# A change to a kernel

A Trainium2 kernel in Tile for eight cores. Each change is traced through the code before it is run; then its result is given, and at the end why.

## The reference

~~~python
import math
import jax, jax.numpy as jnp
from jax import lax
import numpy as np
D_MODEL = 1024
BATCH = 1
SEQ = 1024
DEPTH = 1
N_META = 16
CONV_WIDTH = 3
D_CONV = D_MODEL
CONV_GROUPS = 16
SB_HEAD_DIM = 64
SB_HEADS = 16
D_ATTN = SB_HEADS * SB_HEAD_DIM
N_BRANCH = 2
D_IN = 3 * D_CONV + 3 * D_ATTN + N_BRANCH * D_MODEL
D_FF = 2816
Q_BLOCK = 128
RMS_EPS = 1e-6
kernel_name = "hybrid_shortconv_stickbreaking_convffn_block"
def rms_norm(x, g):
    xf = x.astype(jnp.float32)
    y = xf * lax.rsqrt(jnp.mean(xf * xf, axis=-1, keepdims=True) + RMS_EPS)
    return (y * g.astype(jnp.float32)).astype(x.dtype)
def causal_dwconv(x, w):
    k, c = w.shape
    return lax.conv_general_dilated(
        x, w.reshape(k, 1, c).astype(x.dtype),
        window_strides=(1,), padding=[(k - 1, 0)],
        dimension_numbers=("NWC", "WIO", "NWC"),
        feature_group_count=c)
def stick_breaking_attention(q, k, v):
    seq_len = q.shape[1]
    scale = 1.0 / math.sqrt(q.shape[-1])
    bounds = [(0, N_META)] + [(s, min(s + Q_BLOCK, seq_len))
                              for s in range(N_META, seq_len, Q_BLOCK)]
    outs = []
    for q0, q1 in bounds:
        qb = q[:, q0:q1]
        kb = k[:, :q1]
        vb = v[:, :q1].astype(jnp.float32)
        z = jnp.einsum("bqhd,bkhd->bhqk", qb, kb,
                       preferred_element_type=jnp.float32) * scale
        t_idx = jnp.arange(q0, q1)[:, None]
        s_idx = jnp.arange(q1)[None, :]
        causal = s_idx < t_idx
        log_beta = jax.nn.log_sigmoid(z)
        log_fail = jnp.where(causal, log_beta - z, 0.0)
        survive = lax.cumsum(log_fail, axis=3, reverse=True) - log_fail
        a = jnp.where(causal, jnp.exp(log_beta + survive), 0.0)
        o = jnp.einsum("bhqk,bkhd->bqhd", a, vb)
        outs.append(o.astype(v.dtype))
    return jnp.concatenate(outs, axis=1)
def hybrid_mixer(xn, w_in, conv_w_mix, w_proj_conv, w_proj_attn, b_gate, w_out):
    bsz, seq_len, _ = xn.shape
    h = xn @ w_in
    splits = np.cumsum([D_CONV, D_CONV, D_CONV, D_ATTN, D_ATTN, D_ATTN, D_MODEL])
    b_c, c_c, h_c, q, k, v, g_conv, g_attn = jnp.split(h, list(splits), axis=-1)
    y_conv = b_c * causal_dwconv(c_c * h_c, conv_w_mix)
    branch_conv = y_conv @ w_proj_conv
    hd = (bsz, seq_len, SB_HEADS, SB_HEAD_DIM)
    o = stick_breaking_attention(q.reshape(hd), k.reshape(hd), v.reshape(hd))
    branch_attn = o.reshape(bsz, seq_len, D_ATTN) @ w_proj_attn
    gate_conv = jax.nn.sigmoid(g_conv + b_gate[0])
    gate_attn = jax.nn.sigmoid(g_attn + b_gate[1])
    merged = gate_conv * branch_conv + gate_attn * branch_attn
    return merged @ w_out
def conv_gated_mlp(xn, w_up_gate, conv_w_ffn, w_down):
    u, g = jnp.split(xn @ w_up_gate, 2, axis=-1)
    u = causal_dwconv(u, conv_w_ffn)
    return (jax.nn.gelu(u) * g) @ w_down
def setup_float32(seed: int = 0) -> dict:
    key = jax.random.key(0)
    ks = jax.random.split(key, 16)
    f32 = jnp.float32
    def normal(k, shape, scale):
        return jax.random.normal(k, shape, f32) * scale
    def gain(k):
        return 1.0 + normal(k, (DEPTH, D_MODEL), 0.05)
    return {
        "x": normal(ks[0], (BATCH, SEQ, D_MODEL), 1.0),
        "meta_tokens": normal(ks[1], (N_META, D_MODEL), 1.0),
        "g_pre_mix": gain(ks[2]),
        "w_in": normal(ks[3], (DEPTH, D_MODEL, D_IN), D_MODEL ** -0.5),
        "conv_w_mix": normal(ks[4], (DEPTH, CONV_WIDTH, D_CONV), CONV_WIDTH ** -0.5),
        "w_proj_conv": normal(ks[5], (DEPTH, D_CONV, D_MODEL), D_CONV ** -0.5),
        "w_proj_attn": normal(ks[6], (DEPTH, D_ATTN, D_MODEL), D_ATTN ** -0.5),
        "b_gate": normal(ks[7], (DEPTH, N_BRANCH, D_MODEL), 0.02),
        "w_out": normal(ks[8], (DEPTH, D_MODEL, D_MODEL), D_MODEL ** -0.5),
        "g_post_mix": gain(ks[9]),
        "g_pre_ffn": gain(ks[10]),
        "w_up_gate": normal(ks[11], (DEPTH, D_MODEL, 2 * D_FF), D_MODEL ** -0.5),
        "conv_w_ffn": normal(ks[12], (DEPTH, CONV_WIDTH, D_FF), CONV_WIDTH ** -0.5),
        "w_down": normal(ks[13], (DEPTH, D_FF, D_MODEL), D_FF ** -0.5),
        "g_post_ffn": gain(ks[14]),
    }
def reference_float32(x, meta_tokens, g_pre_mix, w_in, conv_w_mix, w_proj_conv, w_proj_attn,
              b_gate, w_out, g_post_mix, g_pre_ffn, w_up_gate, conv_w_ffn, w_down,
              g_post_ffn):
    bsz = x.shape[0]
    meta = jnp.broadcast_to(meta_tokens[None].astype(x.dtype), (bsz, N_META, D_MODEL))
    h = jnp.concatenate([meta, x], axis=1)
    for layer in range(DEPTH):
        mix = hybrid_mixer(rms_norm(h, g_pre_mix[layer]), w_in[layer], conv_w_mix[layer],
                           w_proj_conv[layer], w_proj_attn[layer], b_gate[layer],
                           w_out[layer])
        h = h + rms_norm(mix, g_post_mix[layer])
        ffn = conv_gated_mlp(rms_norm(h, g_pre_ffn[layer]), w_up_gate[layer],
                             conv_w_ffn[layer], w_down[layer])
        h = h + rms_norm(ffn, g_post_ffn[layer])
    return h[:, N_META:, :]
_drawn_inputs = setup_float32
def setup_float32(seed=0):
    import zlib
    import numpy as np
    out = dict(_drawn_inputs(seed))
    spreads = {}
    factors = {'b_gate': 8.0}
    for name, (base, spread) in spreads.items():
        noise = np.random.default_rng([zlib.crc32(name.encode()), seed]).standard_normal(out[name].shape)
        drawn = base * np.exp(spread * noise) if base else spread * noise
        out[name] = __import__('jax').numpy.asarray(drawn.astype(out[name].dtype))
    for name, factor in factors.items():
        out[name] = (out[name] * factor).astype(out[name].dtype)
    return out
def setup_inputs():
    return {k: jnp.asarray(v).astype(jnp.bfloat16) for k, v in setup_float32(0).items()}
def reference(**inputs):
    out = reference_float32(**{k: v.astype(jnp.float32) for k, v in inputs.items()})
    return jax.tree.map(lambda v: v.astype(jnp.bfloat16), out)
~~~

## The kernel

This version passes the check below.

~~~python
from concourse import mybir
import concourse.bass as bass
from concourse.replica_groups import get_cc_xor_peer_info
bf = mybir.dt.bfloat16
f16 = mybir.dt.float16
f32 = mybir.dt.float32
AF = mybir.ActivationFunctionType
ALU = mybir.AluOpType
ET = mybir.EngineType
GROUPS = [list(range(8))]
EPS = 1e-6
ALL8 = ("core_a", "core_b", "hbm")
def input_shard_spec():
    return {
        "x": (None, ALL8, None),
        "conv_w_mix": (None, None, ALL8),
        "conv_w_ffn": (None, None, ALL8),
    }
class Filler:
    def __init__(self, *gens):
        self.gens = list(gens)
        self.done = 0
    def upto(self, cols):
        self.run(cols - self.done)
    def add(self, g):
        self.gens.append(g)
    def run(self, cols):
        while cols > 0 and self.gens:
            n = next(self.gens[0], None)
            if n is None:
                self.gens.pop(0)
            else:
                cols -= n
                self.done += n
    def drain(self):
        self.run(1 << 60)
class Part:
    def __init__(self, T, half, off, rows, gout):
        self.half, self.off, self.rows, self.gout = half, off, rows, gout
        self.ways = 128 // rows
        self.cols = 1024 // self.ways
        nm = f"{half}_{off}"
        self.hrow = T([128, self.cols], bf, "hrow" + nm)
        self.s = T([128, 3], f32, "sf" + nm)
def kernel(tc, ins, outs):
    nc = tc.nc
    with tc.sbuf_pool(name="sb", bufs=1) as sb, tc.sbuf_pool(name="wk", bufs=2) as wk, tc.psum_pool(
        name="pp", bufs=2
    ) as pp:
        with tc.manual_schedule(engines={ET.PE, ET.DVE, ET.Activation, ET.SP}):
            body(tc, nc, ins, outs[0], sb, wk, pp)
def body(tc, nc, ins, out, sb, wk, pp):
    sy, sc, ve, po, pe = nc.sync, nc.scalar, nc.vector, nc.gpsimd, nc.tensor
    SYNC = mybir.DependencyInfo(mybir.DependencyClass.Sync, mybir.DependencyReason.DATA)
    def T(shape, dt, name, tag=None):
        return sb.tile(shape, dt, name=name, tag=tag or name)
    def after(ins_, dep):
        tc.add_manual_dep(ins_.ins, dep.ins.name, SYNC, reason="load order")
    def colsT(ap):
        return ap.rearrange("(k p) n -> p k n", p=128)
    xr = T([128, 1024], bf, "xr", "s4")
    mr = T([16, 1024], bf, "mr", "s3")
    vr = T([52, 128], bf, "vr")
    po.memset(vr[:], 0.0)
    sy.dma_start(out=xr[:], in_=ins["x"][0])
    sy.dma_start(out=mr[:], in_=ins["meta_tokens"][:, :])
    sy.dma_start(out=vr[0:8, :], in_=ins["g_pre_mix"][0].rearrange("(k p) -> k p", p=128))
    pid_s = sy.partition_id()
    pid_v = ve.partition_id()
    w_in = ins["w_in"][0]
    w6 = T([128, 6, 8, 128], bf, "w6", "w6")
    wq, wk_, wv, wb, wc, wh = (w6[:, i] for i in range(6))
    def win_cols(w, off):
        return sy.dma_start(out=w, in_=colsT(w_in[:, bass.ds(pid_s * 128 + off, 128)]))
    win_cols(wq, 3072)
    win_cols(wk_, 4096)
    for r0, s in ((8, "g_post_mix"), (16, "g_pre_ffn")):
        sy.dma_start(out=vr[r0 : r0 + 8, :], in_=ins[s][0].rearrange("(k p) -> k p", p=128))
    sy.dma_start(out=vr[40:43, :], in_=ins["conv_w_mix"][0])
    for m in range(3):
        n = min(128, 352 - 128 * m)
        sy.dma_start(out=vr[43 + 3 * m : 46 + 3 * m, :n], in_=ins["conv_w_ffn"][0][:, 128 * m : 128 * m + n])
    sy.dma_start(out=vr[24:40, :], in_=ins["b_gate"][0].rearrange("b (k p) -> (b k) p", p=128))
    idb = T([128, 128], bf, "idb")
    epsc = T([128, 1], f32, "epsc")
    po.memset(epsc[:], EPS)
    po.memset(idb[:], 0.0)
    po.affine_select(
        out=idb[:], in_=idb[:], pattern=[[-1, 128]], compare_op=ALU.not_equal, fill=1.0, base=0, channel_multiplier=1
    )
    dmy = T([128, 1], f32, "dmy")
    def preload(func):
        sc.activation(out=dmy[:], in_=epsc[:], func=func)
    preload(AF.Sqrt)
    junk = T([128, 1024], bf, "junk", "s2")
    xnT = T([128, 8, 1040], bf, "xnT", "xnT")
    xo = T([128, 8, 130], bf, "xo")
    xT = T([128, 8, 130], bf, "xT")
    hall = T([128, 9, 16], bf, "hall")
    xh = T([128, 16], bf, "xh")
    xs = T([128, 1024], bf, "xs", "s0")
    ms = T([16, 1024], bf, "ms", "s1")
    ss = T([128, 4], f32, "ss")
    vec = T([128, 52], f32, "vec")
    vec1 = T([128, 8], f32, "vec1")
    sc.activation(out=junk[:, 0:512], in_=xr[:, 0:512], func=AF.Square, accum_out=ss[:, 0:1])
    ve.scalar_tensor_tensor(
        out=junk[:, 512:1024],
        in0=xr[:, 512:1024],
        scalar=1.0,
        in1=xr[:, 512:1024],
        op0=ALU.mult,
        op1=ALU.mult,
        accum_out=ss[:, 1:2],
    )
    pv1 = pp.tile([128, 8], bf, name="pv1", tag="O")
    pe.transpose(pv1[:], vr[0:8, :], idb[0:8, 0:8])
    ve.tensor_scalar(out=ss[:, 1:2], in0=ss[:, 1:2], scalar1=1.0 / 1024, scalar2=EPS, op0=ALU.mult, op1=ALU.add)
    sc.activation(out=ss[:, 2:3], in_=ss[:, 0:1], func=AF.Sqrt, scale=1.0 / 1024, bias=ss[:, 1:2])
    ve.tensor_copy(vec1[:], pv1[:])
    ve.reciprocal(out=ss[:, 2:3], in_=ss[:, 2:3])
    for h in range(2):
        c = slice(512 * h, 512 * h + 512)
        ve.tensor_scalar(out=xs[:, c], in0=xr[:, c], scalar1=ss[:, 2:3], scalar2=None, op0=ALU.mult)
    tps = []
    for g in range(2):
        tp = pp.tile([128, 4, 128], bf, name="tp", tag="A")
        tps.append(tp)
        for k in range(4):
            c = 512 * g + 128 * k
            pe.transpose(tp[:, k, :], xs[:, c : c + 128], idb[:])
    sm = T([16, 2], f32, "sm")
    sc.activation(out=junk[:16, :], in_=mr[:, :], func=AF.Square, accum_out=sm[:, 0:1])
    sc.activation(out=sm[:, 1:2], in_=sm[:, 0:1], func=AF.Sqrt, scale=1.0 / 1024, bias=epsc[:16, :])
    preload(AF.Sigmoid)
    evac = []
    for k in range(0, 8, 2):
        evac.append(
            ve.tensor_tensor(
                out=xo[:, k : k + 2, 2:130],
                in0=tps[k // 4][:, k % 4 : k % 4 + 2, :],
                in1=vec1[:, k : k + 2].unsqueeze(2).broadcast_to([128, 2, 128]),
                op=ALU.mult,
            )
        )
    ve.reciprocal(out=sm[:, 1:2], in_=sm[:, 1:2])
    ve.tensor_scalar(out=ms[:], in0=mr[:], scalar1=sm[:, 1:2], scalar2=None, op0=ALU.mult)
    tm = pp.tile([128, 8, 16], bf, name="tm", tag="P")
    for k in range(8):
        pe.transpose(tm[:, k, :], ms[0:16, 128 * k : 128 * k + 128], idb[0:16, 0:16])
    ve.tensor_tensor(out=xnT[:, :, 0:16], in0=tm[:], in1=vec1[:].unsqueeze(2).broadcast_to([128, 8, 16]), op=ALU.mult)
    queue = []
    def load(fn):
        d = fn()
        if queue:
            if len(queue) >= 3:
                after(d, queue[-3])
        queue.append(d)
    lq = []
    def plan(fn):
        lq.append(fn)
    def pump(n):
        for _ in range(min(n, len(lq))):
            queue.append(lq.pop(0)())
    first = win_cols(wv, 5120)
    after(first, evac[3])
    queue.append(first)
    load(lambda: win_cols(wc, 1024))
    load(lambda: win_cols(wh, 2048))
    load(lambda: win_cols(wb, 0))
    wg = [T([128, 4, 2048], bf, f"wg{i}", f"big{i}") for i in range(2)]
    for i in range(2):
        for k in range(4):
            r0 = 512 * i + 128 * k
            load(lambda: sy.dma_start(out=wg[i][:, k, :], in_=w_in[r0 : r0 + 128, 6144:8192]))
    wpc = T([128, 8, 1024], bf, "wpc", "w1")
    wpa = T([128, 8, 1024], bf, "wpa", "w2")
    wo = T([128, 8, 1024], bf, "wo", "w3")
    for w, s in ((wpc, "w_proj_conv"), (wpa, "w_proj_attn"), (wo, "w_out")):
        for k in range(0, 8, 2):
            plan(lambda w=w, s=s, k=k: sy.dma_start(out=w[:, k : k + 2, :], in_=colsT(ins[s][0][128 * k : 128 * k + 256, :])))
    gout = {n: T([128, 8 * n], bf, f"gout{n}") for n in (64, 32)}
    for n, g in gout.items():
        for h in range(128 // n):
            plan(
                lambda g=g, n=n, h=h: sy.dma_start(
                    out=g[n * h : n * h + n, :],
                    in_=ins["g_post_ffn"][0:1, 8 * n * h : 8 * n * h + 8 * n].partition_broadcast(n),
                )
            )
    wdr = ins["w_down"][0].rearrange("(R q) n -> q R n", q=352)
    wd = [None] * 3
    def load_wd(m, tag):
        wd[m] = T([128, 8, 1024], bf, f"wd{m}", tag)
        n = min(128, 352 - 128 * m)
        for g in range(4):
            load(
                lambda: sy.dma_start(
                    out=wd[m][:n, 2 * g : 2 * g + 2, :], in_=wdr[128 * m : 128 * m + n, 2 * g : 2 * g + 2, :]
                )
            )
    y_all = T([128, 8, 130], bf, "y_all")
    o_all = T([128, 8, 130], bf, "o_all")
    with tc.collective(replica_groups=GROUPS, shared_outs=[xnT[:, :, 16:1040], hall[:, 1:9, :]], sems=5) as cc:
        for i in range(4):
            cc.remote_dma_broadcast_einops(
                xnT[:, 2 * i : 2 * i + 2, 16:1040],
                xo[:, 2 * i : 2 * i + 2, 2:130],
                remote_sem=cc.sems[i],
                repeat="R p k t -> S p k (R t)",
            )
        for i in range(4):
            cc.wait_inc(cc.sems[i], 16, acquire=[xnT[:, 2 * i : 2 * i + 2, 16:1040]])
        ones = T([128, 128], bf, "ones")
        po.memset(ones[:], 1.0)
        msk = T([128, 128], f32, "msk")
        po.memset(msk[:], 1.0)
        po.affine_select(
            out=msk[:], in_=msk[:], pattern=[[1, 128]], compare_op=ALU.is_ge, fill=0.0, base=0, channel_multiplier=-1
        )
        qT = T([128, 1040], f16, "qT")
        kT = T([128, 1040], f16, "kT")
        v = T([128, 9, 128], bf, "v")
        po.memset(v[:, 8, :], 0.0)
        pairm = {n: T([128, 128], f32, f"pairm{n}") for n in (64, 32)}
        for n, t in pairm.items():
            for t0 in range(0, 128, n):
                po.memset(t[t0 : t0 + n], 0.0)
                po.affine_select(
                    out=t[t0 : t0 + n],
                    in_=t[t0 : t0 + n],
                    pattern=[[0, 128 // n], [-1, n]],
                    compare_op=ALU.not_equal,
                    fill=1.0,
                    base=0,
                    channel_multiplier=1,
                )
        tr = pp.tile([128, 8, 128], bf, name="tr", tag="A")
        for k in range(8):
            pe.transpose(tr[:, k, :], xr[:, 128 * k : 128 * k + 128], idb[:])
        ve.tensor_copy(xT[:, :, 2:130], tr[:])
        tm2 = pp.tile([128, 8, 16], bf, name="tm2", tag="P")
        for k in range(8):
            pe.transpose(tm2[:, k, :], mr[0:16, 128 * k : 128 * k + 128], idb[0:16, 0:16])
        ve.tensor_copy(hall[:, 0, :].rearrange("p (k t) -> p k t", k=8), tm2[:, :, 14:16])
        ve.tensor_copy(xh[:].rearrange("p (k t) -> p k t", k=8), xT[:, :, 128:130])
        cc.remote_dma_broadcast_einops(hall[:, 1:9, :], xh[:], remote_sem=cc.sems[4], repeat="R p m -> S p R m")
        cc.wait_inc(cc.sems[4], 16, acquire=[hall[:, 1:9, :]])
    pq = pp.tile([128, 2, 512], f32, name="pq", tag="A")
    pk = pp.tile([128, 2, 512], f32, name="pk", tag="A")
    pqk = pp.tile([128, 2, 16], f32, name="pqk", tag="P")
    for k in range(8):
        for t in (0, 1):
            for w, p in ((wk_, pk), (wq, pq)):
                c0 = 16 + 512 * t
                pe.matmul(p[:, t, :], w[:, k, :], xnT[:, k, c0 : c0 + 512], start=(k == 0), stop=(k == 7))
    for i, w in enumerate((wq, wk_)):
        for k in range(8):
            pe.matmul(pqk[:, i, :], w[:, k, :], xnT[:, k, 0:16], start=(k == 0), stop=(k == 7))
    for t in (0, 1):
        c0 = 16 + 512 * t
        sc.copy(out=kT[:, c0 : c0 + 512], in_=pk[:, t, :])
        ve.tensor_copy(qT[:, 528 - 512 * t : 1040 - 512 * t], pq[:, 1 - t, :])
        if t == 0:
            ve.tensor_copy(kT[:, 0:16], pqk[:, 1, :])
            ve.tensor_copy(qT[:, 0:16], pqk[:, 0, :])
    pv2 = pp.tile([128, 52], bf, name="pv2", tag="O")
    pe.transpose(pv2[:], vr[:, :], idb[0:52, 0:52])
    ve.tensor_copy(vec[:], pv2[:])
    cwm32 = vec[:, 40:43]
    cwf32 = vec[:, 43:52].rearrange("p (m j) -> p m j", m=3)
    c_sb = T([128, 1040], bf, "c_sb", "s0")
    chp = T([128, 1042], bf, "chp", "s1")
    y1 = T([128, 1040], bf, "y1", "s2")
    ysrc = T([128, 1040], bf, "ysrc", "s3")
    h_sb = T([128, 1040], bf, "h_sb", "s5")
    b_sb = T([128, 1040], bf, "b_sb", "s6")
    TT = [(0, 512), (512, 512), (1024, 16)]
    def v_work():
        for g in (1, 0, 2):
            pv = pp.tile([128, 4, 128], f32, name="pv", tag="P")
            for b in range(4 * g, min(4 * g + 4, 9)):
                m, c0 = (128, 16 + 128 * b) if b < 8 else (16, 0)
                for k in range(8):
                    pe.matmul(
                        pv[:m, b - 4 * g, :],
                        xnT[:, k, c0 : c0 + m],
                        wv[:, k, :],
                        start=(k == 0),
                        stop=(k == 7),
                    )
                    if k % 4 == 3:
                        yield 512
            if g < 2:
                sc.copy(out=v[:, 4 * g : 4 * g + 4, :], in_=pv[:])
            else:
                sc.copy(out=v[0:16, 8, :], in_=pv[0:16, 0, :])
    def proj(w, t0, n, p):
        for k in range(8):
            pe.matmul(p[:, :n], w[:, k, :], xnT[:, k, t0 : t0 + n], start=(k == 0), stop=(k == 7))
            yield n
    later = []
    def flush_later():
        while later:
            later.pop(0)()
    def conv_taps():
        ve.tensor_tensor(out=chp[:, 2:1042], in0=c_sb[:], in1=h_sb[:], op=ALU.mult)
        ve.tensor_scalar(out=y1[:], in0=chp[:, 2:1042], scalar1=cwm32[:, 2:3], scalar2=None, op0=ALU.mult)
    def conv_tap(j):
        ve.scalar_tensor_tensor(
            out=y1[:],
            in0=chp[:, j : j + 1040],
            scalar=cwm32[:, j : j + 1],
            in1=y1[:],
            op0=ALU.mult,
            op1=ALU.add,
        )
    def conv_done():
        ve.tensor_tensor(out=ysrc[:], in0=b_sb[:], in1=y1[:], op=ALU.mult)
    def conv_work():
        ve.memset(chp[:, 0:2], 0.0)
        for w, dst in ((wc, c_sb), (wh, h_sb), (wb, b_sb)):
            for t0, n in TT:
                p = pp.tile([128, 512], f32, name="pj", tag="P")
                yield from proj(w, t0, n, p)
                sc.copy(out=dst[:, t0 : t0 + n], in_=p[:, :n])
            if w is wh:
                later.append(conv_taps)
                later.append(lambda: conv_tap(1))
                later.append(lambda: conv_tap(0))
        later.append(conv_done)
    ve.tensor_copy(
        xT[:, :, 0:2].unsqueeze(1),
        hall[:, bass.ds(pid_v, 1), :].rearrange("p o (k t) -> p o k t", k=8),
    )
    ve.tensor_copy(xo[:, :, 0:2], xnT[:, :, bass.ds(pid_v * 128 + 14, 2)])
    HALF = [(0, 66), (66, 64)]
    gt = [T([128, 16, n], bf, f"gt{i}") for i, (_, n) in enumerate(HALF)]
    hT = [T([128, 8, n], bf, f"hT{i}") for i, (_, n) in enumerate(HALF)]
    junk2 = T([128, 512], bf, "junk2")
    PARTS = [Part(T, 0, 0, 64, gout[64]), Part(T, 1, 0, 32, gout[32]), Part(T, 1, 32, 32, gout[32])]
    rr = [[T([128, n], f32, f"r{i}{j}") for j in range(2)] for i, (_, n) in enumerate(HALF)]
    def gates(i):
        c0, n = HALF[i]
        for m0 in range(0, 16, 4):
            p = pp.tile([128, 4, n], f32, name="pg", tag="P")
            for m in range(m0, m0 + 4):
                c = slice(128 * m, 128 * m + 128)
                for k in range(8):
                    pe.matmul(
                        p[:, m - m0, :], wg[k // 4][:, k % 4, c], xo[:, k, c0 : c0 + n], start=(k == 0), stop=(k == 7)
                    )
                yield 8 * n
            for m in range(m0, m0 + 4):
                sc.activation(out=gt[i][:, m, :], in_=p[:, m - m0, :], func=AF.Sigmoid, bias=vec[:, 24 + m : 25 + m])
    def two_banks(i):
        p = pp.tile([128, 2, 512], f32, name="pw", tag="A")
        n = HALF[i][1]
        return p[:, :, 0 : 4 * n].rearrange("p g (m t) -> p g m t", m=4)
    def square(w, src, c0, n, p):
        for m in range(8):
            for k in range(8):
                pe.matmul(
                    p[:, m // 4, m % 4, :],
                    w[:, k, 128 * m : 128 * m + 128],
                    src[:, k, c0 : c0 + n],
                    start=(k == 0),
                    stop=(k == 7),
                )
            yield 8 * n
    def g4(ap):
        return ap.rearrange("p (g m) t -> p g m t", g=2)
    def conv_mm(i, p):
        yield from square(wpc, y_all, *HALF[i], p)
    def conv_ev(i, p):
        for g in range(2):
            s = slice(4 * g, 4 * g + 4)
            ve.tensor_tensor(out=t1[i][:, s, :], in0=gt[i][:, s, :], in1=p[:, g], op=ALU.mult)
    def attn_mm(i, p):
        yield from square(wpa, o_all, *HALF[i], p)
    def attn_ev(i, p):
        for g in range(2):
            s = slice(4 * g, 4 * g + 4)
            s8 = slice(8 + 4 * g, 12 + 4 * g)
            ve.tensor_tensor(out=t2[i][:, s, :], in0=gt[i][:, s8, :], in1=p[:, g], op=ALU.mult)
            ve.tensor_tensor(out=mg[i][:, s, :], in0=t1[i][:, s, :], in1=t2[i][:, s, :], op=ALU.add)
    def out_mm(i, p):
        yield from square(wo, mg[i], 0, HALF[i][1], p)
    def out_ev(i, p):
        n = HALF[i][1]
        for g in range(2):
            s = slice(4 * g, 4 * g + 4)
            sc.activation(out=sq[i][:, s, :], in_=p[:, g], func=AF.Square)
            ve.tensor_tensor(
                out=mx[i][:, s, :],
                in0=p[:, g],
                in1=vec[:, 8:16][:, s].unsqueeze(2).broadcast_to([128, 4, n]),
                op=ALU.mult,
            )
    def norm_sum(i, j):
        n = HALF[i][1]
        ps = pp.tile([128, 66], f32, name="ps", tag="O")
        for k in range(8):
            pe.matmul(ps[:, :n], ones[:], sq[i][:, k, :], start=(k == 0), stop=(k == 7))
        r = rr[i][j]
        sc.activation(out=r[:], in_=ps[:, :n], func=AF.Sqrt, scale=1.0 / 1024, bias=epsc[:])
        ve.reciprocal(out=r[:], in_=r[:])
        return r[:].unsqueeze(1).broadcast_to([128, 8, n])
    def norm_res(i):
        c0, n = HALF[i]
        r = norm_sum(i, 0)
        ve.tensor_tensor(out=hT[i][:], in0=mx[i], in1=r, op=ALU.mult)
        ve.tensor_tensor(out=hT[i][:], in0=hT[i][:], in1=xT[:, :, c0 : c0 + n], op=ALU.add)
        sc.activation(out=sq[i], in_=hT[i][:], func=AF.Square)
    def norm_x2(i):
        n = HALF[i][1]
        r = norm_sum(i, 1)
        for g in range(2):
            s = slice(4 * g, 4 * g + 4)
            ve.tensor_tensor(
                out=x2[i][:, s, :],
                in0=hT[i][:, s, :],
                in1=rr[i][1][:].unsqueeze(1).broadcast_to([128, 4, n]),
                op=ALU.mult,
            )
    def rows(i):
        for p in PARTS:
            if p.half != i:
                continue
            ph = pp.tile([128, p.cols], bf, name="ph", tag="O")
            q = 8 // p.ways
            for k in range(8):
                pe.transpose(
                    ph[p.rows * (k // q) : p.rows * (k // q) + p.rows, 128 * (k % q) : 128 * (k % q) + 128],
                    hT[i][:, k, p.off + HALF[i][1] - 64 : p.off + HALF[i][1] - 64 + p.rows],
                    idb[:],
                )
            ve.tensor_copy(p.hrow[:], ph[:])
    osrc = T([128, 1040], bf, "osrc", "s4")
    ORDER = [7, 6, 5, 4, 3, 2, 1, 0, 8]
    fs, as_ = {}, {}
    def span(i):
        return (16 + 128 * i, 128, 144 + 128 * i) if i < 8 else (0, 16, 16)
    fbufs = [T([128, 2, 1041], f32, f"fbuf{j}", f"f{j}") for j in range(2)]
    zs = {}
    def scores(i):
        q0, m, n = span(i)
        x = max(0, n - 1024)
        pz = [pp.tile([128, 1024], f32, name=f"pz{h}", tag="A") for h in range(2)]
        px = [pp.tile([128, 16], f32, name=f"px{h}", tag="P") for h in range(2)] if x else None
        zs[i] = pz, px
        for c0 in range(x, n, 512):
            w = min(512, n - c0)
            for h in range(2):
                r = slice(64 * h, 64 * h + 64)
                pe.matmul(pz[h][:m, c0 - x : c0 - x + w], qT[r, q0 : q0 + m], kT[r, c0 : c0 + w], start=True, stop=True)
        if x:
            for h in range(2):
                r = slice(64 * h, 64 * h + 64)
                pe.matmul(px[h][:m, :], qT[r, q0 : q0 + m], kT[r, 0:x], start=True, stop=True)
        fill.done += 2 * n
    def fade(i, h):
        q0, m, n = span(i)
        x = max(0, n - 1024)
        f = fs[i] = fbufs[ORDER.index(i) % 2]
        pz, px = zs[i]
        sc.activation(out=f[:m, h, x:n], in_=pz[h][:m, 0 : n - x], func=AF.Sigmoid, scale=-0.125)
        if x:
            sc.activation(out=f[:m, h, 0:x], in_=px[h][:m], func=AF.Sigmoid, scale=-0.125)
        survive(i, h)
    def survive(i, h):
        q0, m, n = span(i)
        f = fs[i]
        if h == 0:
            as_[i] = abuf(i)
        a = as_[i]
        ve.memset(f[:m, h, n : n + 1], 1.0)
        ve.tensor_tensor(out=f[:m, h, n - m : n], in0=f[:m, h, n - m : n], in1=msk[:m, 0:m], op=ALU.max)
        g = f[:m, h, 0:n][:, ::-1]
        ve.tensor_tensor_scan(out=g, data0=g, data1=g, initial=1.0, op0=ALU.mult, op1=ALU.bypass)
        po.tensor_tensor(out=a[:m, h, 0:16], in0=f[:m, h, 1:17], in1=f[:m, h, 0:16], op=ALU.subtract)
        if i < 8:
            po.tensor_tensor(out=a[:, h, 128:], in0=f[:, h, 17 : n + 1], in1=f[:, h, 16:n], op=ALU.subtract)
            if i >= 3:
                flip(i, h, h + 1)
            elif h == 1:
                flip(i, 0, 2)
    abufs = [T([128, 2, 1152], bf, f"abuf{j}", f"a{j}") for j in range(2)]
    for t in abufs:
        po.memset(t[:], 0.0)
    def abuf(i):
        if i == 8:
            return T([16, 2, 16], bf, "abuf8")[:]
        w = 128 * (i + 2)
        return abufs[ORDER.index(i) % 2][:].rearrange("p h s -> p (h s)")[:, 0 : 2 * w].rearrange("p (h s) -> p h s", h=2)
    def blocks(i):
        return [8] + list(range(i + 1))
    def flip(i, h0, h1):
        if i == 8:
            return
        if h0 == 0:
            aTs[i] = wk.tile([128, 18, 128], bf, name="aT")
        sy.dma_start_transpose(
            out=aTs[i][:, h0 * (i + 2) : h1 * (i + 2), :], in_=as_[i][:, h0:h1].rearrange("p h s -> p (h s)")
        )
    def mix_v(i, aT):
        acc = pp.tile([128, 128], f32, name="acc", tag="O")
        bl = blocks(i)
        for x, j in enumerate(bl):
            for h in range(2):
                pe.matmul(
                    acc[64 * h : 64 * h + 64, :],
                    v[:, j, 64 * h : 64 * h + 64],
                    aT[:, h * len(bl) + x, :],
                    start=(x == 0),
                    stop=(x == len(bl) - 1),
                )
        sc.copy(out=osrc[:, 16 + 128 * i : 144 + 128 * i], in_=acc[:])
    def flip8():
        aT = T([16, 2, 16], bf, "aT8")
        pt = pp.tile([128, 8, 128], bf, name="pt", tag="O")
        for h in range(2):
            pe.transpose(pt[:16, h, 0:16], as_[8][0:16, h, 0:16], idb[0:16, 0:16])
        sc.copy(out=aT[:], in_=pt[:16, 0:2, 0:16])
        return aT
    def mix_v8(aT):
        acc = pp.tile([128, 128], f32, name="acc", tag="O")
        for h in range(2):
            pe.matmul(
                acc[64 * h : 64 * h + 64, 0:16], v[0:16, 8, 64 * h : 64 * h + 64], aT[:, h, :], start=True, stop=True
            )
        sc.copy(out=osrc[:, 0:16], in_=acc[:, 0:16])
    conv = conv_work()
    fill = Filler(v_work(), conv, gates(0), gates(1))
    aTs = {}
    def mix(i):
        if i == 8:
            mix_v8(flip8())
        else:
            mix_v(i, aTs[i])
    def at(t):
        fill.upto(int((t - 28.0) * 1950))
    def step(t, fn, *args):
        at(t)
        fn(*args)
    step(28.0, scores, 7)
    fade(7, 0)
    fade(7, 1)
    step(30.3, scores, 6)
    fade(6, 0)
    fade(6, 1)
    step(33.0, scores, 5)
    step(35.6, fade, 5, 0)
    step(38.0, fade, 5, 1)
    pump(2)
    step(39.5, scores, 4)
    step(40.3, fade, 4, 0)
    step(41.5, mix, 7)
    step(42.5, fade, 4, 1)
    pump(2)
    step(43.8, scores, 3)
    step(44.5, fade, 3, 0)
    step(45.5, mix, 6)
    step(46.5, fade, 3, 1)
    pump(1)
    step(47.5, scores, 2)
    step(48.2, fade, 2, 0)
    step(49.6, mix, 5)
    step(50.0, fade, 2, 1)
    pump(1)
    step(51.5, scores, 1)
    step(52.7, mix, 4)
    step(53.5, fade, 1, 0)
    step(54.5, fade, 1, 1)
    pump(1)
    step(55.0, scores, 0)
    fade(0, 0)
    fade(0, 1)
    scores(8)
    fade(8, 0)
    fade(8, 1)
    while conv in fill.gens:
        fill.run(1)
    flush_later()
    mix(3)
    step(58.0, mix, 2)
    step(59.0, mix, 8)
    step(60.0, mix, 1)
    step(61.0, mix, 0)
    pump(len(lq))
    pool2 = [T([128, 2, 1040], bf, f"pool2_{i}", f"a{i}") for i in range(2)]
    def halves(j, r):
        return [pool2[j][:, r, 8 * c0 : 8 * (c0 + n)].rearrange("p (k t) -> p k t", k=8) for c0, n in HALF]
    mg, mx, sq, x2 = halves(0, 0), halves(0, 1), halves(1, 0), halves(1, 1)
    lates = [T([128, 2, 1040], f32, f"late{i}", f"f{i}") for i in range(2)]
    t1 = [lates[0][:, i, 0 : 8 * n].rearrange("p (m t) -> p m t", m=8) for i, (_, n) in enumerate(HALF)]
    t2 = [lates[1][:, 0, 0 : 8 * n].rearrange("p (m t) -> p m t", m=8) for i, (_, n) in enumerate(HALF)]
    xn2 = [T([128, 8, 8, n_], bf, f"xn2{i}", "xnT" if i == 0 else "xn2b") for i, (_, n_) in enumerate(HALF)]
    a_all = [T([128, 8, 3, 64], bf, f"a_all{i}") for i in range(2)]
    with tc.collective(
        replica_groups=GROUPS,
        shared_outs=[y_all[:], o_all[:], xn2[0][:], xn2[1][:], a_all[0][:], a_all[1][:]],
        sems=18,
    ) as cc:
        def exchange(dst, src, s):
            cc.remote_dma_broadcast_einops(
                dst[:, :, 2:130], src[:, 16:1040], remote_sem=cc.sems[s], rearrange="R p (S t) -> S p R t"
            )
            cc.remote_dma_broadcast_einops(
                dst[:, :, 0:2],
                src[:, 14:1038].rearrange("p (S t) -> p S t", S=8)[:, :, 0:2],
                remote_sem=cc.sems[s + 1],
                rearrange="R p S m -> S p R m",
            )
            cc.wait_inc(cc.sems[s], 16, acquire=[dst[:, :, 2:130]])
            cc.wait_inc(cc.sems[s + 1], 16, acquire=[dst[:, :, 0:2]])
        exchange(y_all, ysrc, 14)
        exchange(o_all, osrc, 16)
        fill.drain()
        preload(AF.Sqrt)
        pcA = two_banks(0)
        Filler(conv_mm(0, pcA)).drain()
        conv_ev(0, pcA)
        paA = two_banks(0)
        Filler(attn_mm(0, paA)).drain()
        attn_ev(0, paA)
        pcB = two_banks(1)
        Filler(conv_mm(1, pcB)).drain()
        conv_ev(1, pcB)
        poA = two_banks(0)
        Filler(out_mm(0, poA)).drain()
        out_ev(0, poA)
        paB = two_banks(1)
        fB = Filler(attn_mm(1, paB))
        fB.run(1600)
        norm_res(0)
        fB.drain()
        attn_ev(1, paB)
        norm_x2(0)
        def gather_x2(i):
            for j in range(4):
                cc.remote_dma_broadcast_einops(
                    xn2[i][:, 2 * j : 2 * j + 2].rearrange("p k R t -> p k (R t)"),
                    x2[i][:, 2 * j : 2 * j + 2, :],
                    remote_sem=cc.sems[4 * i + j],
                    repeat="R p k t -> S p k (R t)",
                )
            for j in range(4):
                cc.wait_inc(cc.sems[4 * i + j], 16, acquire=[xn2[i][:, 2 * j : 2 * j + 2]])
        gather_x2(0)
        wu = T([128, 8, 704], bf, "wu", "w6")
        for s in range(2):
            load(
                lambda: sy.dma_start(
                    out=wu[:, :, 352 * s : 352 * s + 352],
                    in_=colsT(ins["w_up_gate"][0][:, bass.ds(pid_s * 352 + 2816 * s, 352)]),
                )
            )
        load_wd(0, "big0")
        load_wd(1, "big1")
        for k in range(8):
            ve.tensor_scalar(
                out=wu[:, k, :], in0=wu[:, k, :], scalar1=vec[:, 16 + k : 17 + k], scalar2=None, op0=ALU.mult
            )
        rows(0)
        poB = two_banks(1)
        Filler(out_mm(1, poB)).drain()
        out_ev(1, poB)
        load_wd(2, "w2")
        uat = T([128, 2, 3, 8, 130], bf, "uat", "w1")
        ua = uat[:, 0]
        aT = [uat[:, 1, :, :, 64 * i : 64 * i + 64] for i in range(2)]
        def up_mm(i, m, pu, pg):
            nm = min(128, 352 - 128 * m)
            off = HALF[i][1] - 64
            for k in range(8):
                lu = wu[:, k, 128 * m : 128 * m + nm]
                lg = wu[:, k, 352 + 128 * m : 352 + 128 * m + nm]
                if i == 0:
                    for h in range(2):
                        pe.matmul(
                            pu[:nm, h, 0:264], lu, xn2[0][:, k, 4 * h : 4 * h + 4, :], start=(k == 0), stop=(k == 7)
                        )
                else:
                    pe.matmul(pu[:nm, 0, :], lu, xn2[1][:, k], start=(k == 0), stop=(k == 7))
                pe.matmul(pg[:nm, :], lg, xn2[i][:, k, :, off:], start=(k == 0), stop=(k == 7))
                yield 1040
        def up_ev(i, m, pu, pg):
            nm = min(128, 352 - 128 * m)
            if i == 0:
                for h in range(2):
                    sc.copy(
                        out=ua[:nm, m, 4 * h : 4 * h + 4, 0:66],
                        in_=pu[:nm, h, 0:264].rearrange("p (R t) -> p R t", R=4),
                    )
            else:
                sc.copy(out=ua[:nm, m, :, 66:130], in_=pu[:nm, 0, :].rearrange("p (R t) -> p R t", R=8))
            c1 = wk.tile([128, 8, 64], bf, name="c1")
            o = 64 * i
            ve.tensor_scalar(
                out=c1[:nm], in0=ua[:nm, m, :, o + 2 : o + 66], scalar1=cwf32[:nm, m, 2:3], scalar2=None, op0=ALU.mult
            )
            for j in (1, 0):
                ve.scalar_tensor_tensor(
                    out=c1[:nm],
                    in0=ua[:nm, m, :, o + j : o + j + 64],
                    scalar=cwf32[:nm, m, j : j + 1],
                    in1=c1[:nm],
                    op0=ALU.mult,
                    op1=ALU.add,
                )
            def fin():
                sc.activation(out=c1[:nm], in_=c1[:nm], func=AF.Gelu_apprx_tanh)
                ve.tensor_tensor(
                    out=aT[i][:nm, m], in0=pg[:nm, :].rearrange("p (R t) -> p R t", R=8), in1=c1[:nm], op=ALU.mult
                )
                s = cc.sems[8 + 3 * i + m]
                cc.remote_dma_broadcast_einops(
                    a_all[i][:nm, :, m, :],
                    aT[i][:nm, m],
                    remote_sem=s,
                    rearrange="R p S t -> S p R t",
                )
                cc.wait_inc(s, 16, acquire=[a_all[i][:nm, :, m, :]])
            return fin
        def up_tiles():
            return (
                pp.tile([128, 2, 512], f32, name="pu", tag="A"),
                pp.tile([128, 512], f32, name="pg2", tag="P"),
            )
        pu, pg = up_tiles()
        f0 = Filler(up_mm(0, 0, pu, pg))
        f0.run(2000)
        norm_res(1)
        f0.run(4000)
        norm_x2(1)
        f0.drain()
        rows(1)
        gather_x2(1)
        gall = T([128, 2, 8, 512], bf, "gall", "w3")
        flat = gall[:].rearrange("p a R n -> p (a R n)")
        gath = []
        o = 0
        for p in PARTS:
            gath.append(flat[:, o : o + 8 * p.cols].rearrange("p (R n) -> p R n", R=8))
            o += 8 * p.cols
        for g in gath:
            po.memset(g[:, 1:8], 0.0)
        fin = up_ev(0, 0, pu, pg)
        fin()
        for i, m in ((0, 1), (0, 2), (1, 0), (1, 1), (1, 2)):
            pu, pg = up_tiles()
            Filler(up_mm(i, m, pu, pg)).drain()
            up_ev(i, m, pu, pg)()
        preload(AF.Sqrt)
    with tc.collective(replica_groups=GROUPS, shared_outs=[g[:, 1:8] for g in gath], sems=3) as cc:
        def down(p, pd):
            i = p.half
            for m in range(3):
                nm = min(128, 352 - 128 * m)
                for R in range(8):
                    for h in range(p.ways):
                        pe.matmul(
                            pd[p.rows * h : p.rows * h + p.rows, :],
                            a_all[i][:nm, R, m, p.off : p.off + p.rows],
                            wd[m][:nm, R, p.cols * h : p.cols * h + p.cols],
                            start=(m == 0 and R == 0),
                            stop=(m == 2 and R == 7),
                        )
                    yield p.cols
        def finish(j, p, pd):
            tf = lates[1][:, 1, 0 : p.cols]
            pt = pp.tile([128, 1], f32, name="pt", tag="P")
            pe.matmul(pt[:], pairm[p.rows][:], p.s[:, 0:1], start=True, stop=True)
            sc.activation(out=p.s[:, 1:2], in_=pt[:], func=AF.Sqrt, scale=1.0 / 1024, bias=epsc[:])
            ve.reciprocal(out=p.s[:, 2:3], in_=p.s[:, 1:2])
            ve.scalar_tensor_tensor(
                out=tf, in0=pd[:], scalar=p.s[:, 2:3], in1=p.gout[:], op0=ALU.mult, op1=ALU.mult
            )
            ve.tensor_tensor(out=gath[j][:, 0, :], in0=tf, in1=p.hrow[:], op=ALU.add)
            for arm in tc.SwitchCoreId([ET.Pool], n=128):
                rank = arm.logical % 8
                if rank:
                    to = get_cc_xor_peer_info(arm.logical, rank)
                    cc.remote_dma(
                        gath[j][:, rank, :],
                        gath[j][:, 0, :],
                        remote_sem=cc.sems[j],
                        pid=to.peer_pid,
                        routing_id=to.peer_routing_id,
                        dma_engine_mask=to.peer_dma_mask,
                    )
                else:
                    cc.wait_entry_barrier(synchronizes=[gath[j][:, 1:8]])
                    n = 0
                    for r in range(1, 8):
                        n += get_cc_xor_peer_info(arm.logical + r, r).peer_dma_mask.bit_count()
                    cc.wait_inc(cc.sems[j], n, acquire=[gath[j][:, 1:8]])
        prev = None
        for j, p in enumerate(PARTS):
            pd = pp.tile([128, p.cols], f32, name="pd", tag="O")
            f = Filler(down(p, pd))
            if prev:
                f.run(1800)
                finish(*prev)
            f.drain()
            sc.activation(out=junk2[:, 0 : p.cols], in_=pd[:], func=AF.Square, accum_out=p.s[:, 0:1])
            prev = (j, p, pd)
        finish(*prev)
    ov = out[0].rearrange("(R t) n -> t R n", R=8)
    for j, p in enumerate(PARTS):
        t0 = 64 * p.half + p.off
        for h in range(p.ways):
            r, c = slice(p.rows * h, p.rows * h + p.rows), slice(p.cols * h, p.cols * h + p.cols)
            (sy if h % 2 == 0 else sc).dma_start(out=ov[t0 : t0 + p.rows, :, c], in_=gath[j][r])
~~~

## The check

Each version is built for the chip and then run in the instruction-level simulator with its race detector on. The run must end, and the outputs must be finite and agree with the reference within bounds. A version can fail by a data race, a semaphore race, a deadlock, NaN or inf, wrong values, a read of memory that it has not written, or a refusal by the build. The simulator fills memory that was never written with NaN and refuses most reads of bytes that still belong to an earlier tile. Tile gives a tile its slot at its first write; tiles of one tag take their slots in the order in which the code first writes them, while other ready work may be reordered; a deadlock over slots is found when the kernel is built.

## Change 1, to the kernel above

~~~diff
--- before.py
+++ after.py
@@ -176,7 +176,7 @@
     wpc = T([128, 8, 1024], bf, "wpc", "w1")
     wpa = T([128, 8, 1024], bf, "wpa", "w2")
     wo = T([128, 8, 1024], bf, "wo", "w3")
-    for w, s in ((wpc, "w_proj_conv"), (wpa, "w_proj_attn"), (wo, "w_out")):
+    for w, s in ((wpa, "w_proj_attn"), (wpc, "w_proj_conv"), (wo, "w_out")):
         for k in range(0, 8, 2):
             plan(lambda w=w, s=s, k=k: sy.dma_start(out=w[:, k : k + 2, :], in_=colsT(ins[s][0][128 * k : 128 * k + 256, :])))
     gout = {n: T([128, 8 * n], bf, f"gout{n}") for n in (64, 32)}
@@ -370,19 +370,19 @@
             yield 8 * n
     def g4(ap):
         return ap.rearrange("p (g m) t -> p g m t", g=2)
-    def conv_mm(i, p):
-        yield from square(wpc, y_all, *HALF[i], p)
-    def conv_ev(i, p):
-        for g in range(2):
-            s = slice(4 * g, 4 * g + 4)
-            ve.tensor_tensor(out=t1[i][:, s, :], in0=gt[i][:, s, :], in1=p[:, g], op=ALU.mult)
     def attn_mm(i, p):
         yield from square(wpa, o_all, *HALF[i], p)
     def attn_ev(i, p):
         for g in range(2):
             s = slice(4 * g, 4 * g + 4)
             s8 = slice(8 + 4 * g, 12 + 4 * g)
-            ve.tensor_tensor(out=t2[i][:, s, :], in0=gt[i][:, s8, :], in1=p[:, g], op=ALU.mult)
+            ve.tensor_tensor(out=t1[i][:, s, :], in0=gt[i][:, s8, :], in1=p[:, g], op=ALU.mult)
+    def conv_mm(i, p):
+        yield from square(wpc, y_all, *HALF[i], p)
+    def conv_ev(i, p):
+        for g in range(2):
+            s = slice(4 * g, 4 * g + 4)
+            ve.tensor_tensor(out=t2[i][:, s, :], in0=gt[i][:, s, :], in1=p[:, g], op=ALU.mult)
             ve.tensor_tensor(out=mg[i][:, s, :], in0=t1[i][:, s, :], in1=t2[i][:, s, :], op=ALU.add)
     def out_mm(i, p):
         yield from square(wo, mg[i], 0, HALF[i][1], p)
@@ -438,6 +438,7 @@
             ve.tensor_copy(p.hrow[:], ph[:])
     osrc = T([128, 1040], bf, "osrc", "s4")
     ORDER = [7, 6, 5, 4, 3, 2, 1, 0, 8]
+    BIG = (7, 6, 5, 4, 3, 2)
     fs, as_ = {}, {}
     def span(i):
         return (16 + 128 * i, 128, 144 + 128 * i) if i < 8 else (0, 16, 16)
@@ -447,7 +448,7 @@
         q0, m, n = span(i)
         x = max(0, n - 1024)
         pz = [pp.tile([128, 1024], f32, name=f"pz{h}", tag="A") for h in range(2)]
-        px = [pp.tile([128, 16], f32, name=f"px{h}", tag="P") for h in range(2)] if x else None
+        px = [pp.tile([128, 16], f32, name=f"px{h}", tag="O") for h in range(2)] if x else None
         zs[i] = pz, px
         for c0 in range(x, n, 512):
             w = min(512, n - c0)
@@ -458,7 +459,7 @@
             for h in range(2):
                 r = slice(64 * h, 64 * h + 64)
                 pe.matmul(px[h][:m, :], qT[r, q0 : q0 + m], kT[r, 0:x], start=True, stop=True)
-        fill.done += 2 * n
+        fill.done += n
     def fade(i, h):
         q0, m, n = span(i)
         x = max(0, n - 1024)
@@ -478,13 +479,12 @@
         ve.tensor_tensor(out=f[:m, h, n - m : n], in0=f[:m, h, n - m : n], in1=msk[:m, 0:m], op=ALU.max)
         g = f[:m, h, 0:n][:, ::-1]
         ve.tensor_tensor_scan(out=g, data0=g, data1=g, initial=1.0, op0=ALU.mult, op1=ALU.bypass)
-        po.tensor_tensor(out=a[:m, h, 0:16], in0=f[:m, h, 1:17], in1=f[:m, h, 0:16], op=ALU.subtract)
+        sub = po if i in BIG else ve
+        sub.tensor_tensor(out=a[:m, h, 0:16], in0=f[:m, h, 1:17], in1=f[:m, h, 0:16], op=ALU.subtract)
         if i < 8:
-            po.tensor_tensor(out=a[:, h, 128:], in0=f[:, h, 17 : n + 1], in1=f[:, h, 16:n], op=ALU.subtract)
-            if i >= 3:
-                flip(i, h, h + 1)
-            elif h == 1:
-                flip(i, 0, 2)
+            sub.tensor_tensor(out=a[:, h, 128:], in0=f[:, h, 17 : n + 1], in1=f[:, h, 16:n], op=ALU.subtract)
+            if i >= 5:
+                flip(i, h)
     abufs = [T([128, 2, 1152], bf, f"abuf{j}", f"a{j}") for j in range(2)]
     for t in abufs:
         po.memset(t[:], 0.0)
@@ -495,14 +495,25 @@
         return abufs[ORDER.index(i) % 2][:].rearrange("p h s -> p (h s)")[:, 0 : 2 * w].rearrange("p (h s) -> p h s", h=2)
     def blocks(i):
         return [8] + list(range(i + 1))
-    def flip(i, h0, h1):
+    slots = [T([128, 2 * (i + 2), 128], bf, f"aT{i}") for i in (7, 6, 5)]
+    def aT_of(i):
+        return slots[ORDER.index(i) % 3]
+    def flip(i, h):
+        sy.dma_start_transpose(
+            out=aT_of(i)[:, h * (i + 2) : (h + 1) * (i + 2), :], in_=as_[i][:, h]
+        )
+    def turn(i):
+        pt = pp.tile([128, 8, 128], bf, name="pt", tag="O")
         if i == 8:
+            for h in range(2):
+                pe.transpose(pt[:16, h, 0:16], as_[8][0:16, h, 0:16], idb[0:16, 0:16])
+            sc.copy(out=aT8[:], in_=pt[:16, 0:2, 0:16])
             return
-        if h0 == 0:
-            aTs[i] = wk.tile([128, 18, 128], bf, name="aT")
-        sy.dma_start_transpose(
-            out=aTs[i][:, h0 * (i + 2) : h1 * (i + 2), :], in_=as_[i][:, h0:h1].rearrange("p h s -> p (h s)")
-        )
+        n = i + 2
+        for h in range(2):
+            for b in range(n):
+                pe.transpose(pt[:, h * n + b, :], as_[i][:, h, 128 * b : 128 * b + 128], idb[:])
+        sc.copy(out=aT_of(i)[:, 0 : 2 * n, :], in_=pt[:, 0 : 2 * n, :])
     def mix_v(i, aT):
         acc = pp.tile([128, 128], f32, name="acc", tag="O")
         bl = blocks(i)
@@ -516,13 +527,8 @@
                     stop=(x == len(bl) - 1),
                 )
         sc.copy(out=osrc[:, 16 + 128 * i : 144 + 128 * i], in_=acc[:])
-    def flip8():
-        aT = T([16, 2, 16], bf, "aT8")
-        pt = pp.tile([128, 8, 128], bf, name="pt", tag="O")
-        for h in range(2):
-            pe.transpose(pt[:16, h, 0:16], as_[8][0:16, h, 0:16], idb[0:16, 0:16])
-        sc.copy(out=aT[:], in_=pt[:16, 0:2, 0:16])
-        return aT
+        fill.done += 150 * (i + 2)
+    aT8 = T([16, 2, 16], bf, "aT8")
     def mix_v8(aT):
         acc = pp.tile([128, 128], f32, name="acc", tag="O")
         for h in range(2):
@@ -532,12 +538,11 @@
         sc.copy(out=osrc[:, 0:16], in_=acc[:, 0:16])
     conv = conv_work()
     fill = Filler(v_work(), conv, gates(0), gates(1))
-    aTs = {}
     def mix(i):
         if i == 8:
-            mix_v8(flip8())
+            mix_v8(aT8)
         else:
-            mix_v(i, aTs[i])
+            mix_v(i, aT_of(i))
     def at(t):
         fill.upto(int((t - 28.0) * 1950))
     def step(t, fn, *args):
@@ -557,44 +562,28 @@
     step(40.3, fade, 4, 0)
     step(41.5, mix, 7)
     step(42.5, fade, 4, 1)
+    flip(4, 0)
+    flip(4, 1)
     pump(2)
     step(43.8, scores, 3)
     step(44.5, fade, 3, 0)
     step(45.5, mix, 6)
     step(46.5, fade, 3, 1)
+    flip(3, 0)
+    flip(3, 1)
     pump(1)
     step(47.5, scores, 2)
     step(48.2, fade, 2, 0)
     step(49.6, mix, 5)
     step(50.0, fade, 2, 1)
+    flip(2, 0)
+    flip(2, 1)
     pump(1)
-    step(51.5, scores, 1)
-    step(52.7, mix, 4)
-    step(53.5, fade, 1, 0)
-    step(54.5, fade, 1, 1)
-    pump(1)
-    step(55.0, scores, 0)
-    fade(0, 0)
-    fade(0, 1)
-    scores(8)
-    fade(8, 0)
-    fade(8, 1)
+    step(51.0, scores, 1)
+    step(52.0, fade, 1, 0)
+    fade(1, 1)
     while conv in fill.gens:
         fill.run(1)
-    flush_later()
-    mix(3)
-    step(58.0, mix, 2)
-    step(59.0, mix, 8)
-    step(60.0, mix, 1)
-    step(61.0, mix, 0)
-    pump(len(lq))
-    pool2 = [T([128, 2, 1040], bf, f"pool2_{i}", f"a{i}") for i in range(2)]
-    def halves(j, r):
-        return [pool2[j][:, r, 8 * c0 : 8 * (c0 + n)].rearrange("p (k t) -> p k t", k=8) for c0, n in HALF]
-    mg, mx, sq, x2 = halves(0, 0), halves(0, 1), halves(1, 0), halves(1, 1)
-    lates = [T([128, 2, 1040], f32, f"late{i}", f"f{i}") for i in range(2)]
-    t1 = [lates[0][:, i, 0 : 8 * n].rearrange("p (m t) -> p m t", m=8) for i, (_, n) in enumerate(HALF)]
-    t2 = [lates[1][:, 0, 0 : 8 * n].rearrange("p (m t) -> p m t", m=8) for i, (_, n) in enumerate(HALF)]
     xn2 = [T([128, 8, 8, n_], bf, f"xn2{i}", "xnT" if i == 0 else "xn2b") for i, (_, n_) in enumerate(HALF)]
     a_all = [T([128, 8, 3, 64], bf, f"a_all{i}") for i in range(2)]
     with tc.collective(
@@ -614,28 +603,52 @@
             )
             cc.wait_inc(cc.sems[s], 16, acquire=[dst[:, :, 2:130]])
             cc.wait_inc(cc.sems[s + 1], 16, acquire=[dst[:, :, 0:2]])
+        step(53.2, mix, 4)
+        step(54.0, scores, 0)
+        fade(0, 0)
+        fade(0, 1)
+        scores(8)
+        fade(8, 0)
+        fade(8, 1)
+        step(55.5, mix, 3)
+        step(56.5, turn, 1)
+        step(57.0, mix, 2)
+        step(57.5, turn, 0)
+        step(57.8, mix, 1)
+        turn(8)
+        step(58.5, mix, 0)
+        mix(8)
+        flush_later()
+        exchange(o_all, osrc, 16)
         exchange(y_all, ysrc, 14)
-        exchange(o_all, osrc, 16)
+        pump(len(lq))
         fill.drain()
+        pool2 = [T([128, 2, 1040], bf, f"pool2_{i}", f"a{i}") for i in range(2)]
+        def halves(j, r):
+            return [pool2[j][:, r, 8 * c0 : 8 * (c0 + n)].rearrange("p (k t) -> p k t", k=8) for c0, n in HALF]
+        mg, mx, sq, x2 = halves(0, 0), halves(0, 1), halves(1, 0), halves(1, 1)
+        lates = [T([128, 2, 1040], f32, f"late{i}", f"f{i}") for i in range(2)]
+        t1 = [lates[0][:, i, 0 : 8 * n].rearrange("p (m t) -> p m t", m=8) for i, (_, n) in enumerate(HALF)]
+        t2 = [lates[1][:, 0, 0 : 8 * n].rearrange("p (m t) -> p m t", m=8) for i, (_, n) in enumerate(HALF)]
         preload(AF.Sqrt)
+        paA = two_banks(0)
+        Filler(attn_mm(0, paA)).drain()
+        attn_ev(0, paA)
         pcA = two_banks(0)
         Filler(conv_mm(0, pcA)).drain()
         conv_ev(0, pcA)
-        paA = two_banks(0)
-        Filler(attn_mm(0, paA)).drain()
-        attn_ev(0, paA)
-        pcB = two_banks(1)
-        Filler(conv_mm(1, pcB)).drain()
-        conv_ev(1, pcB)
+        paB = two_banks(1)
+        Filler(attn_mm(1, paB)).drain()
+        attn_ev(1, paB)
         poA = two_banks(0)
         Filler(out_mm(0, poA)).drain()
         out_ev(0, poA)
-        paB = two_banks(1)
-        fB = Filler(attn_mm(1, paB))
+        pcB = two_banks(1)
+        fB = Filler(conv_mm(1, pcB))
         fB.run(1600)
         norm_res(0)
         fB.drain()
-        attn_ev(1, paB)
+        conv_ev(1, pcB)
         norm_x2(0)
         def gather_x2(i):
             for j in range(4):
~~~

### Trace

1. The diff, in order.
   - Load plan: `wpa` (tag w2) now comes before `wpc` (w1).
   - `attn_ev` writes `t1`. `conv_ev` writes `t2` and the sum `mg`.
   - `BIG` is new.
   - `px` moves from PSUM tag P to tag O. The filler credit falls from `2 * n` to `n`.
   - The subtraction runs on `po` for tiles 7..2 and on `ve` for 1, 0 and 8. `flip` is per head, and automatic only for i >= 5.
   - `slots` (tags aT7, aT6, aT5) replaces the `wk` tile `aT`. `turn` transposes on the PE through tag O. `aT8` is allocated once, and `mix_v` adds a credit.
   - Explicit flips serve tiles 4, 3 and 2. Tiles 1, 0 and 8, most late mixes and `pump(len(lq))` move inside the second collective.
   - `exchange(o_all)` comes first. `pool2` and `lates` are created later. The attention and conv square products swap places.

2. Slot rotation. `ORDER.index(i) % 3` gives 7→0, 6→1, 5→2, 4→0, 3→1, 2→2, 1→0, 0→1. Blocks needed are 2(i+2): 18, 16, 14, then 12, 10, 8, 6, 4. Slot 0 holds 18, slot 1 holds 16 and slot 2 holds 14, so each later user fits.
   Could a later tile overwrite a slot before its mix reads it? `step(41.5, mix, 7)` precedes `flip(4, 0)`. Mix 6 (45.5) precedes `flip(3, 0)`, and mix 5 (49.6) precedes `flip(2, 0)`. Mix 4 (53.2) precedes turn 1 (56.5), and mix 3 (55.5) precedes turn 0 (57.5). These tiles are tracked, so each write waits for the earlier reads. Closed by that trace order.

3. Who fills aT before each mix? Tiles 7, 6 and 5 are flipped in `survive`. Tiles 4, 3 and 2 have two explicit flips each, after `fade(i, 1)`. Tiles 1, 0 and 8 get `turn` before their mix: 56.5/57.8, 57.5/58.5, and `turn(8)` before `mix(8)`. `mix_v` reads index `h * len(bl) + x` with len(bl) = i + 2. `turn` writes `h * n + b` with n = i + 2, and `flip` writes `h * (i + 2)` onward. The indices agree.

4. `abufs` reuse. a0 serves 7, 5, 3, 1 and a1 serves 6, 4, 2, 0. Tile 2 writes a1 at 48.2, and `flip(4, ...)` was issued before that. Tile 1 writes a0 after `flip(3, ...)`, and tile 0 writes a1 after `flip(2, ...)`. `turn(1)` runs after `fade(0, ...)`, but that touched a1 only.
   Are columns 16:128 of a head's first block stale? For i=1, w=384, head 1 starts at column 384. Columns 400:512 hold old values of tile 3 or earlier. They were written and are finite, and after the transpose they meet rows 16..127 of `v[:, 8, :]`, which `po.memset(v[:, 8, :], 0.0)` zeroed; only rows 0:16 are refilled. The product is zero.

5. `turn` operands. `pt` is [128, 8, 128] bf16, 2048 bytes, one bank. Tile 1 uses 6 blocks and tile 0 uses 4, and the copy reads exactly `0 : 2 * n`. Input, identity and output are all bf16. The Trainium skill's PSUM page says transposes write the input dtype, and the even unit-step runs of 128 elements fill aligned words. Tile 8 writes [16, 16] per head and copies `pt[:16, 0:2, 0:16]` into a [16, 2, 16] tile. Legal.

6. PSUM tags. Through the end of attention, tag O holds pv1, pv2, px0, px1, then acc and pt tiles. `x` is nonzero only for i=7 (n=1040, x=16). Could the px pair block an O slot for ever? `fade(7, 0)` and `fade(7, 1)` read px at once, and the next O user is mix 7. Every acc or pt is followed directly by its `sc.copy`. Gates suspended in the filler hold tag P only, and the scores use A. Score pairs in A alternate with their fades: scores 1 after fade 2, scores 0 after fade 1, scores 8 after fade 0. Bank total is A 4, P 2, O 2 = 8. No cycle.

7. Filler credits. Is `v` complete before mix 7? At 41.5 the target is int(13.5 × 1950) = 26325. Credits so far are 1040 + 912 + 784 + 656 = 3392, so at least about 22900 columns of filler ran, against 9 × 1024 = 9216 for `v_work`. Conv (24960 columns) is finished by the `while conv in fill.gens` loop before the collective, so `later` holds all four functions when `flush_later` runs.

8. SBUF sum in bytes per partition, 32-byte padding: s0..s6 14592; vr, idb, ones, msk, pairm 2304; w6 12288; xnT 16640; xo, xT, y_all, o_all, qT, kT 12480; v 2304; small vectors, hall and xh 704; big0/1 32768; w1..w3 49152; gout 1536; gt 4160; hT 2080; junk2 1024; the parts 2144; rr 1088; f0/f1 16704; a0/a1 9216; abuf8 and aT8 128; xn2b 8192; a_all 6144; c1 2048. That makes 197696. The old aT took 2 × 4608 = 9216; the new slots take 4608 + 4096 + 3584 = 12288. New total 209984, against about 212,800 usable. It fits, with about 2,800 bytes left.

9. Second collective. `xn2[0]` sits in xnT. Could a peer write there while xnT is still read? Its readers are v_work, conv and the early `xo` copy, all traced before entry; the gates read `xo`. `y_all`, `o_all` and `a_all` have their own tags. All Pool subtractions (tiles 7..2) and all DMA transposes are traced before entry; inside, the subtraction runs on `ve` and the transpose on the PE, so attention needs neither Pool nor a crossbar transpose there. Semaphores stay distinct: 16/17 for o_all, 14/15 for y_all, 0..7 and 8..13 for the rest. Every core issues them in the same order. `osrc[:, 0:16]` comes from `mix(8)` and `ysrc` from `conv_done`, both traced before their exchanges.

10. Vector subtraction. For i=1, `a[:, h, 128:]` is 256 wide and `f[:, h, 17:273]` minus `f[:, h, 16:272]` matches. Column n is the 1.0 memset. Both inputs start at partition 0, so the quadrant hang does not arise.

11. Tail. `pool2` and `lates` are first written after the last turn and fade. `attn_ev(i)` fills `t1[i]` from gate 8.., `conv_ev(i)` fills `t2[i]` from gate 0.. and sums; the sum is symmetric. `t2[0]` and `t2[1]` overlap in `lates[1][:, 0]`, yet `conv_ev(0)` finishes its add ahead of `conv_ev(1)` in DVE order, and the tile is tracked. `out_mm(0)` follows `conv_ev(0)`, and `out_mm(1)` follows `conv_ev(1)`. Loads: 18 planned, pumps 2+2+1+1 = 6, the remaining 12 before the first square. `uat` in w1 comes after the last `wpc` read, `wd2` in w2 after `wpa`.

12. Weighing. No step led to a failure. The riskiest new access is `turn` writing slots 0 and 1 that tiles 4 and 3 used; it is closed by `step(53.2, mix, 4)` and `step(55.5, mix, 3)` standing before it. Remaining doubt lies in the about 2,800 bytes of SBUF and in the builder's handling of the longer collective. The forecast is a pass.

Verdict before the run: it passes the check (chance of passing: 85 in 100).

### Result

The version passed the check.

## Why change 1 passed

A near version gave wrong values:

~~~text
AssertionError: relative error 1.845058e-01 > 2e-2
assert 0.18450581564346885 < 0.02
~~~

From that version to this one:

~~~diff
--- before.py
+++ after.py
@@ -484,6 +484,6 @@
         if i < 8:
             sub.tensor_tensor(out=a[:, h, 128:], in0=f[:, h, 17 : n + 1], in1=f[:, h, 16:n], op=ALU.subtract)
-            if i in BIG:
-                flip(i, h, h + 1)
+            if i >= 5:
+                flip(i, h)
     abufs = [T([128, 2, 1152], bf, f"abuf{j}", f"a{j}") for j in range(2)]
     for t in abufs:
@@ -499,7 +499,7 @@
     def aT_of(i):
         return slots[ORDER.index(i) % 3]
-    def flip(i, h0, h1):
+    def flip(i, h):
         sy.dma_start_transpose(
-            out=aT_of(i)[:, h0 * (i + 2) : h1 * (i + 2), :], in_=as_[i][:, h0:h1].rearrange("p h s -> p (h s)")
+            out=aT_of(i)[:, h * (i + 2) : (h + 1) * (i + 2), :], in_=as_[i][:, h]
         )
     def turn(i):
@@ -563,4 +563,6 @@
     step(41.5, mix, 7)
     step(42.5, fade, 4, 1)
+    flip(4, 0)
+    flip(4, 1)
     pump(2)
     step(43.8, scores, 3)
@@ -568,4 +570,6 @@
     step(45.5, mix, 6)
     step(46.5, fade, 3, 1)
+    flip(3, 0)
+    flip(3, 1)
     pump(1)
     step(47.5, scores, 2)
@@ -573,4 +577,6 @@
     step(49.6, mix, 5)
     step(50.0, fade, 2, 1)
+    flip(2, 0)
+    flip(2, 1)
     pump(1)
     step(51.0, scores, 1)
~~~

The riskiest point is the shared transpose buffer. `slots[ORDER.index(i) % 3]` gives tiles 7 and 4 one buffer, 6 and 3 the next, 5 and 2 the third. These are single tile objects, so a later write gets no fresh slot: the rule, from the code, is that a mix reads whatever write stands last before it in the trace.

Here `flip(4, 0)` and `flip(4, 1)` stand after `step(41.5, mix, 7)`. The flips of tile 3 follow mix 6, and those of tile 2 follow mix 5.

The near version flipped inside `survive` under `if i in BIG:`. There `step(40.3, fade, 4, 0)` transposed tile 4's head 0 into blocks 0:6 ahead of mix 7, replacing six of the nine blocks of tile 7's head 0. In the same way tile 3 took five of tile 6's eight, and tile 2 four of tile 5's seven. Everything stayed ordered and finite, so nothing but the comparison could object: relative error 1.845058e-01 against 2e-2. The message names no tile, but only the placing of these flips differs in effect.

In the original kernel, early flips were safe because `wk.tile([128, 18, 128], bf, name="aT")` made a new tile each time, whose first write waited for a free slot.

The trace in hindsight. The forecast was right. Step 2 decided it: it asked whether a later tile overwrites a slot before its mix, and answered with mix 7 before `flip(4, 0)`, mix 6 before `flip(3, 0)` and mix 5 before `flip(2, 0)`. That is the order the near version broke.

No conclusion proved false, but at least two details were wrong. Step 1 moves tile 1 whole into the second collective, while `step(51.0, scores, 1)` and both its fades still stand before entry; only its turn and mix moved. Step 9's list of the readers of xnT leaves out the q and k projections into `pq`, `pk` and `pqk`, which are also traced before entry, so its answer holds. Step 12 put the greatest risk on the writes of `turn`, while the near version failed on the flips of tiles 4, 3 and 2. The recounts agree: at least 22933 filler columns before mix 7, conv at 24960, six pumped loads of 18, and 209984 bytes of SBUF, leaving about 2,800.

The pass settles both doubts of step 12, the SBUF margin and the builder's acceptance of the longer collective. It does not test the chip.

To carry over. When a change replaces a per-use pool tile with a few fixed tiles indexed by a modulus, check for each slot that the old user's last read stands before the new user's first write in the code, per head and not per tile.
